# A change to a kernel

A Trainium2 kernel in Tile. Each change is traced through the code before it is run; then its result is given, and at the end why.

## The inputs

From the reference program:

~~~python
D_MODEL = 1024
BATCH = 1
SEQ = 512
DEPTH = 1
HEAD_DIM = 64
POOL_WINDOWS = (2, 4, 8, 16)
POOL_WIDTH = D_MODEL // 4
POOL_GROUP = POOL_WIDTH // len(POOL_WINDOWS)
RWKV_WIDTH = 3 * D_MODEL // 8
RWKV_HEADS = RWKV_WIDTH // HEAD_DIM
DECAY_LORA = 64
ICLR_LORA = 64
GATE_LORA = 128
VRES_LORA = 32
RWKV_GN_EPS = 64e-5
RWKV_COLS = 3 * RWKV_WIDTH + DECAY_LORA + ICLR_LORA + GATE_LORA
MLSTM_WIDTH = D_MODEL - POOL_WIDTH - RWKV_WIDTH
MLSTM_HEADS = MLSTM_WIDTH // HEAD_DIM
MLSTM_CONV = 4
MLSTM_CHUNK = 64
MLSTM_COLS = 4 * MLSTM_WIDTH + 2 * MLSTM_HEADS
D_MIX = POOL_WIDTH + RWKV_WIDTH + MLSTM_WIDTH
D_IN = POOL_WIDTH + RWKV_COLS + MLSTM_COLS
N_EXPERTS = 32
TOP_K = 4
D_FF = D_MODEL
SWIGLU_LIMIT = 7.0
SWIGLU_ALPHA = 1.702
MOE_BLOCK = 256
LN_EPS = 1e-5
DEEPNORM_ALPHA = (2 * DEPTH) ** 0.25
DEEPNORM_BETA = (8 * DEPTH) ** -0.25
kernel_name = 'hybrid_pool_rwkv7_mlstm_moe_deepnorm'
F32 = jnp.float32
~~~

The reference program's inputs, by name, type and shape:

~~~text
x: float32 [1, 512, 1024]
w_in: float32 [1, 1024, 3212]
pool_w: float32 [1, 4, 64, 64]
pool_scale: float32 [1, 256]
rwkv_mu: float32 [1, 1408]
rwkv_w0: float32 [1, 384]
rwkv_w2: float32 [1, 64, 384]
rwkv_a0: float32 [1, 384]
rwkv_a2: float32 [1, 64, 384]
rwkv_g2: float32 [1, 128, 384]
rwkv_kk_scale: float32 [1, 384]
rwkv_ka: float32 [1, 384]
rwkv_rk: float32 [1, 6, 64]
rwkv_lnx_g: float32 [1, 384]
rwkv_lnx_b: float32 [1, 384]
rwkv_v0: float32 [0, 384]
rwkv_v1: float32 [0, 1024, 32]
rwkv_v2: float32 [0, 32, 384]
mlstm_conv_w: float32 [1, 4, 768]
mlstm_conv_b: float32 [1, 768]
mlstm_b_i: float32 [1, 6]
mlstm_b_f: float32 [1, 6]
mlstm_norm_g: float32 [1, 384]
w_out: float32 [1, 1024, 1024]
ln1_g: float32 [1, 1024]
ln1_b: float32 [1, 1024]
router_w: float32 [1, 1024, 32]
router_b: float32 [1, 32]
w_gate_up: float32 [1, 32, 1024, 2048]
b_gate_up: float32 [1, 32, 2048]
w_down: float32 [1, 32, 1024, 1024]
b_down: float32 [1, 32, 1024]
ln2_g: float32 [1, 1024]
ln2_b: float32 [1, 1024]
~~~

## The kernel

This version passes the check below. Parts that the changes do not touch are left out, as marked.

~~~python
import math
from contextlib import ExitStack
import numpy as np
import concourse.bass as bass
import concourse.tile as tile
from concourse import mybir
import concourse._compat as _compat
def _warn_once_fixed(msg, *args, **kwargs):
    kwargs.pop("level", None)
_compat.warn_once_per_call_stack = _warn_once_fixed
_compat.log.warn_once_per_call_stack = _warn_once_fixed
try:
    bass.log.warn_once_per_call_stack = _warn_once_fixed
# ... lines 14 to 18 left out
I32 = mybir.dt.int32
U32 = mybir.dt.uint32
AF = mybir.ActivationFunctionType
OP = mybir.AluOpType
AX = mybir.AxisListType
PSUM = bass.MemoryType.PSUM
DRAM = bass.MemoryType.DRAM
T, D, NT, NK = 512, 1024, 4, 8
NE, FF = 32, 1024
KAPPA = math.exp(-0.5)
ALPHA = 2.0 ** 0.25
CAP = 96
OB = 104
PADROWS = 128
CONST_W = {}
def _consts():
    P = np.arange(128)
    cols = {}
    cols["ident"] = np.eye(128)
    strict = (P[:, None] < P[None, :]).astype(np.float64)
    incl = (P[:, None] <= P[None, :]).astype(np.float64)
    cols["mask2"] = np.concatenate([strict, incl], 1)
    cols["mneg"] = np.where(incl > 0, 0.0, -30000.0)
    cols["bd1"] = (P[:, None] // 64 == P[None, :] // 64).astype(np.float64)
    sel = np.zeros((128, 3, 128))
# ... lines 44 to 46 left out
    cols["sel"] = sel.reshape(128, 384)
    rc = np.zeros((128, 2, 16))
    rp = np.zeros((128, 2))
    for j in range(2):
        for h in range(2):
            w = (2, 4, 8, 16)[2 * j + h]
            rc[64 * h:64 * h + 64, j, :] = 1.0 / np.minimum(np.arange(16) + 1, w)
            rp[64 * h:64 * h + 64, j] = 1.0 / w
# ... lines 55 to 61 stand in the diff
    cols["bd2"] = (P[:, None] // 64 == np.arange(2)[None]).astype(np.float64)
    at, parts = {}, []
    n = 0
    for k, a in cols.items():
        at[k] = (n, a.shape[1])
        n += a.shape[1]
        parts.append(a)
    return np.concatenate(parts, 1).astype(np.float32), at
# ... lines 70 to 78 left out
WC = 520
class Trunk:
    def __init__(self, ctx, tc, a):
        self.ctx, self.tc, self.nc, self.a = ctx, tc, tc.nc, a
    def setup(self):
        nc, tc, a = self.nc, self.tc, self.a
        self.cp = cp = self.ctx.enter_context(tc.tile_pool(name="const", bufs=1))
        self.dp = self.ctx.enter_context(tc.tile_pool(name="dram", bufs=1, space=DRAM))
        self.ident = cp.tile([128, 128], F32, name="ident")
        nc.scalar.dma_start(self.ident, a["consts"][:, 0:128])
        self.C = cp.tile([128, CONSTS.shape[1] - 128], F32, name="cst")
        nc.scalar.dma_start(self.C, a["consts"][:, 128:])
        self.c = {k: self.C[:, o - 128:o - 128 + n] for k, (o, n) in CAT.items() if k != "ident"}
        self.wd = self.dp.tile([6, T], F32, name="wd")
        self.tab = self.dp.tile([NE * 512, 2], F32, name="tab")
        self.hd = self.dp.tile([T + PADROWS, D], F32, name="hd")
        self.yd = self.dp.tile([T + PADROWS, D], F32, name="yd")
    def params(self):
        nc, a, cp = self.nc, self.a, self.sp
        prow = cp.tile([NPR, 128], F32, name="prow")
        for key, src in (("mu", a["rwkv_mu"]), ("w0", a["rwkv_w0"]), ("a0", a["rwkv_a0"]),
# ... lines 100 to 102 left out
            s = bass.AP(tensor=src.tensor, offset=src.offset, ap=[[128, n], [1, 128]])
            nc.scalar.dma_start(prow[PAT[key]:PAT[key] + n], s)
        p = self.bank()
        nc.tensor.transpose(p[:, :NPR], prow, self.ident[:NPR, :NPR])
        self.pc = cp.tile([128, NPR], F32, name="pcol")
        nc.vector.tensor_copy(self.pc, p[:, :NPR])
        self.omm = cp.tile([128, 11], F32, name="omm")
        nc.vector.tensor_scalar(self.omm, self.col("mu", 0, 11), -1.0, 1.0, OP.mult, OP.add)
        self.half = cp.tile([128, 9], F32, name="half")
        for i, key in enumerate(("w0", "a0", "ka")):
            nc.vector.tensor_scalar(self.half[:, 3 * i:3 * i + 3], self.col(key, 0, 3), 0.5, None, OP.mult)
    def slot(self, tag, name, dt=F32):
        n, bufs = SLOTS[tag]
        return (self.vp if tag == "v" else self.gp).tile([128, n], dt, name=name, tag=tag, bufs=bufs)
    def col(self, key, j, n=1):
        return self.pc[:, PAT[key] + j:PAT[key] + j + n]
    def bank(self, tag="ps"):
        return self.ps.tile([128, 512], F32, name=tag, tag=tag, bufs=4 if tag == "ps" else 2)
    def split(self, src, hi, lo, eng=None):
        nc = self.nc
        nc.scalar.activation(hi, src, AF.Copy)
        return (eng or nc.vector).tensor_tensor(lo, src, hi, OP.subtract)
    def wtiles(self, k, n):
        return [self.wp.tile([128, WC], dt, name=nm, tag=nm, bufs=self.wbufs[nm])[:, :k * n].rearrange("p (k c) -> p k c", k=k)
                for nm, dt in (("wraw", F32), ("whi", F32R), ("wlo", F32R))]
    def bcast(self, t, src, n):
        return self.nc.scalar.dma_start(t, bass.AP(tensor=src.tensor, offset=src.offset, ap=[[0, 128], [1, n]]))
    def load_x(self):
        nc = self.nc
        self.xhi = [self.slot("x", f"xhi{q}", F32R)[:, :2048].rearrange("p (k t) -> p k t", k=4) for q in range(2)]
        self.xlo = [self.slot("x", f"xlo{q}", F32R)[:, :2048].rearrange("p (k t) -> p k t", k=4) for q in range(2)]
        xs = [None] * NT
        for half in range(2):
            c = slice(512 * half, 512 * half + 512)
            for i in range(NT):
                if half == 0 and i % 2 == 0:
                    x = self.slot("t", f"xraw{i}")
# ... lines 140 to 142 left out
        for k in range(NK):
            p = self.bank()
            for i in range(NT):
                nc.tensor.transpose(p[:, i * 128:(i + 1) * 128], xs[i][:, k * 128:(k + 1) * 128], self.ident)
            self.split(p, self.xhi[k // 4][:, k % 4], self.xlo[k // 4][:, k % 4])
    def load_w(self, c0, n, m, eng=None):
        src = self.a["w_in"].rearrange("(k p) c -> p k c", p=128)
        out = []
        for q in range(0, NK, m):
            raw, hi, lo = self.wtiles(m, n)
            self.nc.sync.dma_start(raw, src[:, q:q + m, c0:c0 + n])
            self.split(raw, hi, lo, eng)
# ... lines 155 to 167 left out
    def ml_vo(self):
        nc = self.nc
        s = self.sV1 = self.slot("t", "V1")
        self.V1 = s[:, :1560].rearrange("p (i h v) -> p i h v", i=NT, h=6)
        nc.gpsimd.memset(self.V1[:, :, :, 64:65], 1.0)
        s = self.slot("t", "so")
# ... lines 174 to 176 left out
        for q in range(3):
            w = self.load_w(2432 + 256 * q, 256, 2, nc.gpsimd)
            ps = [self.bank("pi" if i < 2 else "pm") for i in range(NT)]
            for k in range(NK):
                hi, lo = w[k]
                for i in range(NT):
                    t = slice(i * 128, i * 128 + 128)
# ... lines 184 to 187 left out
            for i in range(NT):
                p, V = ps[i], self.V1[:, i]
                v4 = lambda x: x.rearrange("p (h v) -> p h v", v=64)
                if q == 0:
                    nc.scalar.activation(V[:, 0:4, 0:64], v4(p[:, :256]), AF.Copy)
                elif q == 1:
                    nc.scalar.activation(V[:, 4:6, 0:64], v4(p[:, 0:128]), AF.Copy)
# ... lines 195 to 200 left out
    def ml_qk(self, js):
        nc = self.nc
        if 0 in js:
            self.cv = self.slot("v", "cv")
            qs, ks = self.sqk = self.slot("v", "qs"), self.slot("v", "ks")
            self.q2 = [qs[:, j * 512:j * 512 + 512] for j in range(3)]
            self.k2 = [ks[:, j * 512:j * 512 + 512] for j in range(3)]
        for j in js:
            p = self.inproj_T(1664 + 128 * j)
            x, th = (self.cv[:, (j % 2) * 1024 + 512 * z:(j % 2) * 1024 + 512 * z + 512] for z in range(2))
            nc.scalar.activation(x, p, AF.Identity, bias=self.col("cb", j), scale=self.col("cw", 18 + j))
            for s in range(1, 4):
                nc.vector.scalar_tensor_tensor(x[:, s:], p[:, :T - s], self.col("cw", 6 * (3 - s) + j), x[:, s:], OP.mult, OP.add)
            nc.scalar.activation(th, x, AF.Tanh, scale=0.5)
            nc.vector.scalar_tensor_tensor((self.q2 if j < 3 else self.k2)[j % 3], th, 1.0, x, OP.add, OP.mult)
    def ml_gates(self):
        nc = self.nc
        raw, hi, lo = self.wtiles(NK, 38)
        src = self.a["w_in"].rearrange("(k p) c -> p k c", p=128)
        bias = self.sp.tile([38, 1], F32, name="gbias")
        nc.gpsimd.memset(raw, 0.0)
        for o, c0, b in ((0, 3200, "mlstm_b_i"), (32, 3206, "mlstm_b_f")):
            nc.sync.dma_start(raw[:, :, o:o + 6], src[:, :, c0:c0 + 6])
            b = self.a[b]
            nc.scalar.dma_start(bias[o:o + 6], bass.AP(tensor=b.tensor, offset=b.offset, ap=[[1, 6], [1, 1]]))
# ... lines 226 to 244 left out
        nc.scalar.activation(ab, ab, AF.Exp, scale=-1.0)
        nc.scalar.activation(ab, ab, AF.Ln, bias=1.0)
# ... lines 247 to 283 left out
        nc.sync.dma_start(DW, bass.AP(tensor=self.wd.tensor, offset=self.wd.offset + i * 128, ap=[[0, 128], [T, 6], [1, 128]]))
# ... lines 285 to 364 left out
    def head_norm(self, src, dst, eps):
        nc, sm = self.nc, self.sp
        st = sm.tile([128, 6, 6], F32, name="bst", bufs=2)
# ... lines 368 to 377 left out
    def pool(self):
# ... lines 379 to 386 left out
        for j in range(2):
# ... lines 388 to 392 left out
            for step in range(2 + 2 * j):
                rows = slice(64, 128) if step == 1 + 2 * j else slice(0, 128)
# ... lines 395 to 412 left out
        nc.scalar.activation(dst, p, AF.Copy, scale=self.omm[:, j:j + 1])
# ... lines 414 to 437 left out
        self.rt = [sv[:, 1536:2048], sb[:, 1536:2048]]
# ... lines 439 to 456 left out
    def rwkv_prep(self, j):
# ... lines 458 to 464 left out
        kt, at, bt, u = s1[:, 0:512], s1[:, 1548:2060], nr, kk
# ... lines 466 to 476 left out
        nc.scalar.activation(E, cs, AF.Exp, scale=-KAPPA)
        nc.scalar.activation(Ei, cs, AF.Exp, scale=KAPPA)
# ... lines 479 to 499 left out
        rt = self.rt[j]
# ... lines 501 to 530 left out
    def rwkv_scores(self, j):
        nc, c = self.nc, self.c
        at, bt, kt, cj = self.pj[j]
        rt = self.rt[j]
        for i in range(NT):
            ti = slice(i * 128, i * 128 + 128)
            tm = self.sp.tile([128, 2, 2, 128], F32, name="mkv", tag="mkv", bufs=2)
            mab, mrb, yrk, _ = self.M[i]
            for hh in range(2):
                hd = 2 * j + hh
                rows = slice(64 * hh, 64 * hh + 64)
# ... lines 542 to 550 left out
            for hh in range(2):
                hd = 2 * j + hh
# ... lines 553 to 557 left out
    def rwkv_base(self):
        nc = self.nc
        sa, sb = self.slot("t", "ba"), self.slot("t", "bb")
# ... lines 561 to 566 left out
        for i in range(NT):
            for q in range(4):
                b = slice(32 * q, 32 * q + 32)
                src, dst = self.M[i][0][b, :, b], v24(dc)[b, 6 * i:6 * i + 6]
                nc.scalar.activation(dst, src, AF.Copy)
# ... lines 572 to 577 left out
        for t in range(31):
            v = pr[:, :(t + 1) * (31 - t)].rearrange("p (j s) -> p j s", j=t + 1)
            nc.vector.tensor_tensor(v, xb[:, 0:t + 1, t].unsqueeze(2).to_broadcast([96, t + 1, 31 - t]),
                                    mb[:, t, t + 1:].unsqueeze(1).to_broadcast([96, t + 1, 31 - t]), OP.mult)
# ... lines 582 to 587 left out
    def after(self, ins, what, how=mybir.DependencyClass.NoSync):
        self.tc.add_manual_dep(ins.ins, what.ins.name, mybir.DependencyInfo(how, mybir.DependencyReason.DATA),
                               reason="storage")
    def rwkv_base_out(self):
        nc = self.nc
        xtc, xc = self.base_out
        self.XT, self.X = [], []
        sx = self.slot("x", "X")
# ... lines 596 to 598 left out
        for q2 in range(2):
            s1 = self.slot("x", "XT")
            self.after(nc.gpsimd.memset(s1[:, :1536], 0.0), self.m_ins)
            for ii in range(2):
                i = 2 * q2 + ii
                XT = s1[:, ii * 768:ii * 768 + 768].rearrange("p (h t) -> p h t", h=6)
                X = sx[:, i * 384:i * 384 + 384].rearrange("p (h t) -> p h t", h=6)
                for q in range(4):
                    b = slice(32 * q, 32 * q + 32)
                    nc.scalar.activation(XT[b, :, b], xtc[b, 6 * i:6 * i + 6], AF.Copy)
                    if q < 2:
                        nc.vector.tensor_copy(X[b, :, b], xc[b, 6 * i:6 * i + 6])
                self.XT.append(XT)
                self.X.append(X)
        self.yb = sx
        p = self.bank()
        for i in range(NT):
            nc.tensor.transpose(p[:, i * 128:i * 128 + 128], self.bonT[:, i * 128:i * 128 + 128], self.ident)
        nc.scalar.activation(self.bon, p.rearrange("p (i j h) -> p i j h", i=NT, j=4)[:, :, 0:3, 0:2], AF.Copy)
    def rwkv_inv(self, i):
        nc = self.nc
        X, XT, M, R = self.X[i], self.XT[i], self.M[i][0], self.R[i]
# ... lines 621 to 626 left out
        for b in (0, 64):
            lo, hi = slice(b, b + 32), slice(b + 32, b + 64)
# ... lines 629 to 636 left out
            if b == 0:
# ... lines 638 to 640 left out
                nc.scalar.activation(X[hi, :, 0:32], p2[hi, :192].rearrange("p (h s) -> p h s", h=6), AF.Copy)
            nc.vector.tensor_copy(XT[lo, :, hi], p[lo, :192].rearrange("p (h s) -> p h s", h=6))
        lo, hi = slice(0, 64), slice(64, 128)
        p = self.bank()
        for h in range(6):
            nc.tensor.matmul(p[hi, h * 64:h * 64 + 64], M[lo, h, hi], X[lo, h], start=True, stop=True)
# ... lines 647 to 654 left out
        for g in range(2):
# ... lines 656 to 658 left out
            else:
                nc.scalar.activation(W[:, :, 3 * g:3 * g + 3], src, AF.Copy)
        p = self.bank()
        for j in range(3):
            nc.tensor.transpose(p[:, j * 128:j * 128 + 128], W[:, 0, 2 * j:2 * j + 2], self.ident)
        self.inv_ins = nc.vector.tensor_copy(AT, p[:, :384].rearrange("p (j t) -> p j t", j=3))
        return W, AT, U, R.rearrange("p h c -> p (h c)")
    def rwkv_chain(self, i, st, w):
# ... lines 667 to 671 left out
        else:
            p = self.bank()
            for j in range(3):
                nc.tensor.matmul(p[:, j * 128:j * 128 + 128], AT[:, j], st[:, j], start=True, stop=True)
            nc.vector.tensor_tensor(U, p[:, :384].rearrange("p (h v) -> p h v", h=6), W[:, 1], OP.add)
        sn = None
        if i < NT - 1:
            sn = self.Sb[i % 2]
            if i:
                for hh in range(2):
                    r = slice(64 * hh, 64 * hh + 64)
                    nc.vector.tensor_tensor(self.SF[r], self.H[r, :, i], st[r, :, r], OP.add)
# ... lines 684 to 686 left out
            for hh in range(2):
                r = slice(64 * hh, 64 * hh + 64)
                src = self.SF[r] if i else self.H[r, :, 0]
                nc.vector.tensor_tensor(self.SF[r], p[r, :384].rearrange("p (j v) -> p j v", j=3)[:, :, r], src, OP.add)
                nc.vector.tensor_tensor(sn[r, :, r], self.SF[r], self.Fs[r, :, i].unsqueeze(2).to_broadcast([64, 3, 64]), OP.mult)
        py = self.bank()
        for j in range(3):
            if i:
                nc.tensor.matmul(py[:, j * 128:j * 128 + 128], self.rt[j][:, i * 128:i * 128 + 128], st[:, j], start=True, stop=False)
# ... lines 696 to 700 left out
    def rwkv_post(self, i, w):
# ... lines 702 to 707 left out
        nc.scalar.activation(g, p[:, :384], AF.Copy)
        bon = self.bon[:, i].rearrange("p j h -> p (j h)")
        nc.gpsimd.tensor_tensor(v6(b), v6(self.Vt[:, i]), bon.unsqueeze(2).to_broadcast([128, 6, 64]), OP.mult)
# ... lines 711 to 715 left out
        nc.vector.tensor_tensor(yf, yf, b, OP.add)
        return yf
    def prod3(self, o, x, w, first, last):
        nc = self.nc
        nc.tensor.matmul(o, x[0], w[0], start=first, stop=False)
        nc.tensor.matmul(o, x[0], w[1], start=False, stop=False)
        nc.tensor.matmul(o, x[1], w[0], start=False, stop=last)
# ... lines 723 to 728 stand in the diff
            for t in ([slice(i * 128, i * 128 + 128) for i in range(NT)] if k == 0 else [slice(0, 512)]):
                src = self.M[t.start // 128][3] if k == 0 else self.yp if k == 1 else self.mm[:, k - 5]
                self.after(nc.scalar.activation(hi[:, t], src, AF.Copy), self.ml_ins)
                nc.gpsimd.tensor_tensor(lo[:, t], src, hi[:, t], OP.subtract)
            mix[k] = (hi, lo)
        self.res = []
        for q in range(2):
            s = self.slot("x", f"res{q}")
            for j in range(2):
# ... lines 738 to 741 left out
                self.res.append(r)
        for half in range(2):
            c0 = 512 * half
            ps = [self.bank("pi" if i < 2 else "pm") for i in range(NT)]
            for k in (0, 1, 5, 6, 7):
                raw, hi, lo = self.wtiles(1, 512)
                nc.sync.dma_start(raw[:, 0], self.a["w_out"][k * 128:k * 128 + 128, c0:c0 + 512])
                self.split(raw, hi, lo, nc.gpsimd)
                for i in range(NT):
                    t = slice(i * 128, i * 128 + 128)
                    self.prod3(ps[i], [z[:, t] for z in mix[k]], [hi[:, 0], lo[:, 0]], k == 0, k == 7)
            for i in range(NT):
                r = self.res[i][:, c0:c0 + 512]
                self.gate_ins = nc.vector.scalar_tensor_tensor(r, r, ALPHA, ps[i], OP.mult, OP.add)
    def out_second_weights(self):
        nc = self.nc
        s = [self.slot("x" if q < 2 else "t", f"wo{q}", F32R) for q in range(3)]
        self.wo = [[(s[q][:, 512 * z:512 * z + 512], s[q][:, 1024 + 512 * z:1536 + 512 * z]) for z in range(2)] for q in range(3)]
        for z in range(2):
            for q, k in enumerate((2, 3, 4)):
                raw = self.wp.tile([128, WC], F32, name="wraw", tag="wraw", bufs=self.wbufs["wraw"])[:, :512]
                nc.sync.dma_start(raw, self.a["w_out"][k * 128:k * 128 + 128, 512 * z:512 * z + 512])
                hi, lo = self.wo[q][z]
                self.after(nc.scalar.activation(hi, raw, AF.Copy), self.gate_ins)
                nc.gpsimd.tensor_tensor(lo, raw, hi, OP.subtract)
        s = self.slot("t", "ln1")
        self.lng, self.lnb = s[:, 0:1024], s[:, 1024:2048]
        for t, n in ((self.lng, "ln1_g"), (self.lnb, "ln1_b")):
            src = self.a[n]
            d = nc.scalar.dma_start(t, bass.AP(tensor=src.tensor, offset=src.offset, ap=[[0, 128], [1, D]]))
# ... lines 772 to 780 stand in the diff
        nc = self.nc
        st = sm.tile([128, 2, 6], F32, name="lst", bufs=2)
        mv = sm.tile([128, 8], F32, name="lmv", bufs=2)
        for q in range(2):
            nc.vector.bn_stats(st[:, q], r[:, 512 * q:512 * q + 512])
        nc.vector.bn_aggr(mv[:, 0:2], st)
        nc.vector.tensor_scalar(mv[:, 2:3], mv[:, 1:2], 1e-5, None, OP.add)
        self.rsqrt(mv[:, 3:4], mv[:, 2:3], mv[:, 4:5])
        nc.vector.scalar_tensor_tensor(mv[:, 5:6], mv[:, 0:1], -1.0, mv[:, 3:4], OP.mult, OP.mult)
        for q in range(2):
            c = slice(512 * q, 512 * q + 512)
            nc.scalar.activation(r[:, c], r[:, c], AF.Identity, bias=mv[:, 5:6], scale=mv[:, 3:4])
            nc.vector.tensor_tensor(r[:, c], r[:, c], g[:, c], OP.mult)
            (nc.gpsimd if q else nc.vector).tensor_tensor(r[:, c], r[:, c], b[:, c], OP.add)
# ... lines 795 to 801 stand in the diff
        t = slice(i * 128, i * 128 + 128)
        r = self.res[i]
        for half in range(2):
            cs = slice(512 * half, 512 * half + 512)
            p = self.bank("pi")
            for q in range(3):
                self.prod3(p, [z[:, q] for z in mr], self.wo[q][half], q == 0, q == 2)
            nc.vector.tensor_tensor(r[:, cs], p, r[:, cs], OP.add)
        self.layer_norm(sp, r, self.lng, self.lnb)
# ... lines 811 to 821 stand in the diff
                nc.tensor.transpose(p[:, k * 128:k * 128 + 128], r[:, (4 * q + k) * 128:(4 * q + k) * 128 + 128], self.ident)
            nc.scalar.activation(hT[:, 4 * q:4 * q + 4], p.rearrange("p (k t) -> p k t", k=4), AF.Copy)
        p = self.bank()
# ... lines 825 to 881 stand in the diff
        nc.gpsimd.memset(self.onesb, 1.0)
        self.trib = sp.tile([128, 128], BF, name="trib")
        nc.vector.tensor_copy(self.trib, c["mask2"][:, 0:128])
        m = sp.tile([128, NT, NE], F32, name="mk")
# ... lines 886 to 929 stand in the diff
        self.nchunk = 0
        self.mw = ctx.enter_context(tc.tile_pool(name="moe", bufs=1, reuse_waits="tile"))
        self.ring = ctx.enter_context(tc.tile_pool(name="ring", bufs=1, reuse_waits="tile"))
        self.mps = ctx.enter_context(tc.tile_pool(name="mps", bufs=1, space=PSUM))
    def moe_biases(self):
        nc, mw, b = self.nc, self.mw, self.a["b_gate_up"]
        raw = mw.tile([128, 2304], F32, name="glu")
        src = lambda q, w: bass.AP(tensor=b.tensor, offset=b.offset + 1024 * q, ap=[[2048, NE], [w, 1024 // w], [1, w]])
        for q in range(2):
            for s in range(2):
                nc.scalar.dma_start(raw[64 * s:64 * s + 64, 512 * q:512 * q + 512], src(q, 512))
            nc.scalar.dma_start(raw[:, 1024 + 256 * q:1280 + 256 * q], src(q, 256))
        hi = mw.tile([128, 1536], F32R, name="bhi")
        lo = mw.tile([128, 512], F32R, name="blo")
        nc.scalar.activation(hi, raw[:, 0:1536], AF.Copy)
        nc.vector.tensor_tensor(hi[64:128, 0:1024], raw[64:128, 0:1024], hi[64:128, 0:1024], OP.subtract)
        nc.vector.tensor_tensor(lo, raw[:, 1024:1536], hi[:, 1024:1536], OP.subtract)
        self.b0 = [hi[:, 0:512], hi[:, 512:1024]]
        self.b2 = [hi[:, 1024:1536], lo]
    def chunk(self):
# ... lines 950 to 954 left out
        else:
            w = self.slot(tag, "wc")[:, 0:2048]
        return w, (self.m_ins if tag == "r" else self.ring_ins) if self.nchunk <= 18 else None
    def load(self, dst, src, gate):
        i = self.nc.sync.dma_start(dst, src)
        if gate is not None:
            self.after(i, gate)
    def load_gu(self, e):
        out = []
        for k in range(NK):
            w, gate = self.chunk()
            self.load(w, self.a["w_gate_up"][e, k * 128:(k + 1) * 128], gate)
            out.append(w)
        return out
    def load_dn(self, e):
        out = []
        for k in range(0, NK, 2):
            w, gate = self.chunk()
            self.load(w.rearrange("p (k c) -> p k c", k=2), self.a["w_down"][e, k * 128:(k + 2) * 128].rearrange("(k p) c -> p k c", p=128), gate)
            out += [w[:, 0:1024], w[:, 1024:2048]]
        return out
    def expert_gather(self, e):
        x = self.mw.tile([128, D], F32, name="xg", bufs=2)
        self.nc.gpsimd.indirect_dma_start(out=x[0:CAP], out_offset=None, in_=self.hd,
                                          in_offset=bass.IndirectOffsetOnAxis(ap=self.gidx[:, e:e + 1], axis=0))
# ... lines 980 to 982 left out
    def expert_xT(self, e, x):
        nc = self.nc
        xT = self.mw.tile([128, NK, CAP], F32, name="xT", bufs=2)
        for q in range(2):
            p = self.tbank()
            for k in range(4):
                nc.tensor.transpose(p[:, k * CAP:k * CAP + CAP], x[0:CAP, (4 * q + k) * 128:(4 * q + k) * 128 + 128], self.ident[0:CAP, 0:CAP])
            nc.scalar.activation(xT[:, 4 * q:4 * q + 4], p[:, :4 * CAP].rearrange("p (k t) -> p k t", k=4), AF.Copy)
        sel = self.mw.tile([128, 2, 128], F32R, name="sel", bufs=2)
        nc.vector.tensor_scalar(sel[:, 0], self.c["bsel0"], 2.0 * e, None, OP.is_equal)
        nc.vector.tensor_scalar(sel[:, 1], self.c["bsel2"], 4.0 * e, None, OP.is_equal)
# ... lines 994 to 1013 left out
    def swiglu(self, p):
# ... lines 1015 to 1017 left out
        for o, n, g, l in ((0, 512, p[0], p[1]), (512, 256, p[2][:, 0:256], p[2][:, 256:512])):
            c = slice(o, o + n)
# ... lines 1020 to 1025 left out
    def swiglu_T(self, t):
        nc = self.nc
        aT = self.mw.tile([128, 6, 128], F32, name="aT", bufs=2)
        for z0, n in ((0, 4), (4, 2)):
            p = self.tbank()
            for z in range(n):
                nc.tensor.transpose(p[:, z * 128:z * 128 + 128], t[:, (z0 + z) * 128:(z0 + z) * 128 + 128], self.ident)
            nc.scalar.activation(aT[:, z0:z0 + n], p[:, 0:128 * n].rearrange("p (z t) -> p z t", z=n), AF.Copy)
        return aT
    def dn(self, e, aT, wd):
# ... lines 1036 to 1048 left out
        for g, p in enumerate((p0, p2)):
            n = 512 >> g
            o = self.mw.tile([128, n], F32, name=f"eo{g}")
            nc.scalar.activation(o, p, AF.Copy, scale=self.gate[:, g, e:e + 1])
            sts.append(nc.gpsimd.indirect_dma_start(out=self.yd.rearrange("t (c f) -> (t c) f", f=n),
                                                    out_offset=bass.IndirectOffsetOnAxis(ap=self.sidx[:, g, e:e + 1], axis=0),
                                                    in_=o, in_offset=None, compute_op=OP.add))
        self.tc.declare_no_dep(sts[1].ins, sts[0].ins, reason="rows of other slots")
# ... lines 1057 to 1059 left out
    def experts(self):
# ... lines 1061 to 1065 left out
        for e in range(NE):
# ... lines 1067 to 1069 left out
            for k in range(NK):
                self.gu_mm(p, k, t, w[k])
                if k == 3:
                    if e + 1 < NE:
# ... lines 1074 to 1076 left out
                    if e + 2 < NE:
# ... lines 1078 to 1083 left out
    def overflow(self):
        nc, tc = self.nc, self.tc
        most = nc.values_load(self.mxi[0:1, 0:1], min_val=0, max_val=T)
        with tc.If(most > CAP):
            with ExitStack() as ctx:
                pool = ctx.enter_context(tc.tile_pool(name="ov", bufs=1))
                wp = ctx.enter_context(tc.tile_pool(name="ovw", bufs=4))
# ... lines 1091 to 1101 stand in the diff
        tb = pool.tile([OB, 2], F32, name="otb")
        nc.sync.dma_start(tb, self.tab.rearrange("(e s) c -> e s c", e=NE)[de, s0:s0 + OB].rearrange("o s c -> (o s) c"))
        ti = pool.tile([OB, 1], I32, name="oti")
        nc.vector.tensor_copy(ti, tb[:, 0:1])
        x = pool.tile([OB, D], F32, name="ox")
        nc.gpsimd.indirect_dma_start(out=x, out_offset=None, in_=self.hd, in_offset=bass.IndirectOffsetOnAxis(ap=ti[:, 0:1], axis=0))
        bb = pool.tile([1, 2 * D], F32, name="obb")
        nc.sync.dma_start(bb, a["b_gate_up"][de])
        def flip(src, name):
            dst = pool.tile([128, NK, OB], F32, name=name)
            for q in range(2):
                p = ps.tile([128, 512], F32, name="otr", tag="otr", bufs=2)
                for k in range(4):
                    nc.tensor.transpose(p[:, k * OB:k * OB + OB], src[:, (4 * q + k) * 128:(4 * q + k) * 128 + 128], self.ident[0:OB, 0:OB])
                nc.vector.tensor_copy(dst[:, 4 * q:4 * q + 4], p[:, :4 * OB].rearrange("p (k t) -> p k t", k=4))
            return dst
        def product(xT, w, n, b):
            p = [ps.tile([OB, 512], F32, name=f"op{q}") for q in range(n // 512)]
            for k in range(NK):
                wt = wp.tile([128, 2 * D], F32, name="ow")[:, :n]
# ... lines 1122 to 1128 left out
        p = product(flip(x, "oxT"), a["w_gate_up"], 2 * D, bb)
        act = pool.tile([OB, D], F32, name="oact")
# ... lines 1131 to 1139 left out
        p = product(flip(act, "oaT"), a["w_down"], D, None)
        o = pool.tile([OB, D], F32, name="oo")
        for q in range(2):
            nc.vector.tensor_scalar(o[:, 512 * q:512 * q + 512], p[q], tb[:, 1:2], None, OP.mult)
        nc.gpsimd.indirect_dma_start(out=self.yd, out_offset=bass.IndirectOffsetOnAxis(ap=ti[:, 0:1], axis=0),
                                     in_=o, in_offset=None, compute_op=OP.add)
    def tail(self, out):
        nc, tc, a = self.nc, self.tc, self.a
        with tc.tile_pool(name="tail", bufs=1, reuse_waits="tile") as tp:
            g = tp.tile([128, D], F32, name="g2")
            b = tp.tile([128, D], F32, name="b2")
            self.bcast(g, a["ln2_g"], D)
            self.bcast(b, a["ln2_b"], D)
            for i in range(NT):
                t = slice(i * 128, i * 128 + 128)
                r = tp.tile([128, D], F32, name="yt", bufs=4)
                nc.sync.dma_start(r, self.yd[t])
                self.layer_norm(tp, r, g, b)
                (nc.scalar if i % 2 else nc.sync).dma_start(out[t], r)
def trunk(tc, a, out):
    nc = tc.nc
    with ExitStack() as ctx:
        t = Trunk(ctx, tc, a)
        t.setup()
        t.nring, t.wbufs = 1, dict(wraw=2, whi=3, wlo=3)
        with ExitStack() as c0:
            t.gp = c0.enter_context(tc.tile_pool(name="gp", bufs=1))
            with ExitStack() as c1:
                t.sp = c1.enter_context(tc.tile_pool(name="small", bufs=1))
                t.wp = c1.enter_context(tc.tile_pool(name="wp", bufs=1))
                t.vp = c1.enter_context(tc.tile_pool(name="vp", bufs=1))
                t.ps = c1.enter_context(tc.tile_pool(name="psum", bufs=1, space=PSUM))
# ... lines 1172 to 1189 left out
                st = None
                for i in range(NT):
                    st = t.rwkv_chain(i, st, w[i])
# ... lines 1193 to 1195 left out
                a, st = {}, None
                for i in range(NT + 2):
                    if i < NT:
                        a[i] = t.ml_scores(i)
                    if 0 < i <= NT:
                        st = t.ml_state(i - 1, a[i - 1], st)
                    if i > 1:
                        t.ml_out(i - 2, a[i - 2])
                m = [t.rwkv_post(i, w[i]) for i in range(NT)]
                t.out_first()
                t.out_second_weights()
                for i in range(NT + 1):
                    if i < NT:
                        t.out_second(i, m[i])
# ... lines 1210 to 1215 stand in the diff
        t.overflow()
        t.tail(out)
NAMES = ['x', 'w_in', 'pool_w', 'pool_scale', 'rwkv_mu', 'rwkv_w0', 'rwkv_w2', 'rwkv_a0', 'rwkv_a2', 'rwkv_g2',
         'rwkv_kk_scale', 'rwkv_ka', 'rwkv_rk', 'rwkv_lnx_g', 'rwkv_lnx_b', 'mlstm_conv_w', 'mlstm_conv_b',
         'mlstm_b_i', 'mlstm_b_f', 'mlstm_norm_g', 'w_out', 'ln1_g', 'ln1_b', 'router_w', 'router_b',
         'w_gate_up', 'b_gate_up', 'w_down', 'b_down', 'ln2_g', 'ln2_b']
def kernel(**inputs):
# ... lines 1223 to 1225 left out
    arrays = {n: np.ascontiguousarray(np.asarray(inputs[n])[0]) for n in NAMES}
    arrays["consts"] = CONSTS
    args = {n: nc.dram_tensor(n, a.shape, mybir.dt.from_np(a.dtype), kind="ExternalInput").ap() for n, a in arrays.items()}
    out = nc.dram_tensor("out", (T, D), F32, kind="ExternalOutput").ap()
# ... lines 1230 to 1232 left out
    return r.results[0]["out"].reshape(1, T, D)
~~~

## The check

Each version is built for the chip and then run in the instruction-level simulator with its race detector on. The run must end, and the outputs must be finite and agree with the reference within bounds. A version can fail by a data race, a semaphore race, a deadlock, NaN or inf, wrong values, a read of memory that it has not written, or a refusal by the build. The simulator fills memory that was never written with NaN and refuses most reads of bytes that still belong to an earlier tile. Tile gives a tile its slot at its first write; tiles of one tag take their slots in the order in which the code first writes them, while other ready work may be reordered; a deadlock over slots is found when the kernel is built. The race detector takes semaphore waits and drains, with what follows from them, as order. Queue order serves between TensorE's matmuls and transposes, except in the row-tile case below; on another engine it does not order a compute instruction's write after an earlier compute instruction's read, whatever the distance. It also counts as data races, when nothing orders them, two engines on one PSUM bank and 32-partition quadrant, reads included; two matmuls from different row tiles of one tiling mode into one bank and quadrant; and two Pool instructions in which different Q7 cores both read or both write the same 16 partitions, the cores being counted from each operand's start partition. A wait on an engine's compute instruction covers its earlier compute instructions. Most reads of SBUF or PSUM bytes last written under another tensor's name are refused, padding included.

## Change 1, to the kernel above

~~~diff
--- before.py
+++ after.py
@@ -55,7 +55,9 @@
     cols["rc"] = rc.reshape(128, 32)
     cols["rp"] = rp
     cols["iota32"] = np.tile(np.arange(32)[None], (128, 1))
-    cols["tok"] = P[:, None] + 128 * np.arange(4)[None]
+    cols["iota96"] = np.tile(np.arange(CAP)[None], (128, 1))
+    cols["tok"] = P[:, None] + 128 * np.arange(4)[None] - T
+    cols["pad"] = T + P[:, None]
     cols["cq"] = np.stack([P // 64, P // 32], 1)
     cols["bsel0"] = P[:, None] % 64 - P[None, :] // 64
     cols["bsel2"] = P[:, None] - P[None, :] // 32
@@ -723,6 +725,7 @@
     def out_first(self):
         nc = self.nc
         sl = [self.slot("v", f"mix{q}", F32R) for q in range(3)]
+        self.bdn = sl[2][:, 1024:2048]
         mix = {}
         for n, k in enumerate((0, 1, 5, 6, 7)):
             hi, lo = (sl[z // 4][:, z % 4 * 512:z % 4 * 512 + 512] for z in (2 * n, 2 * n + 1))
@@ -772,9 +775,13 @@
             self.after(d, self.gate_ins)
         self.rw = self.sp.tile([128, NK, NE], F32, name="rw")
         nc.scalar.dma_start(self.rw, self.a["router_w"].rearrange("(k p) e -> p k e", p=128))
-        self.bdn = self.sp.tile([128, 256], F32, name="bdn")
         b = self.a["b_down"]
-        nc.scalar.dma_start(self.bdn, bass.AP(tensor=b.tensor, offset=b.offset, ap=[[256, 4], [D, NE], [1, 256]]))
+        for q in range(2):
+            raw = self.wp.tile([128, WC], F32, name="wraw", tag="wraw", bufs=self.wbufs["wraw"])[0:96, :512]
+            nc.scalar.dma_start(raw, bass.AP(tensor=b.tensor, offset=b.offset + 512 * q, ap=[[0, 3], [D, NE], [1, 512]]))
+            hi = self.bdn[0:96, 512 * q:512 * q + 512]
+            nc.scalar.activation(hi, raw, AF.Copy)
+            nc.vector.tensor_tensor(hi[64:96], raw[64:96], hi[64:96], OP.subtract)
         self.rb = self.sp.tile([128, NE], F32, name="rb")
         self.bcast(self.rb, self.a["router_b"], NE)
     def layer_norm(self, sm, r, g, b):
@@ -795,7 +802,7 @@
     def out_second(self, i, mixr):
         nc, sp, c = self.nc, self.sp, self.c
         mr = [self.wp.tile([128, WC], F32R, name=nm, tag=nm, bufs=self.wbufs[nm])[:, :384].rearrange("p (k t) -> p k t", k=3) for nm in ("whi", "wlo")]
-        p = self.bank("pm")
+        p = self.bank()
         for k in range(3):
             nc.tensor.transpose(p[:, k * 128:k * 128 + 128], mixr[:, k * 128:k * 128 + 128], self.ident)
         self.split(p[:, :384].rearrange("p (k t) -> p k t", k=3), mr[0], mr[1])
@@ -811,11 +818,10 @@
         nc.scalar.dma_start(self.hd[t], r)
     def out_route(self, i):
         nc, sp, c = self.nc, self.sp, self.c
-        t = slice(i * 128, i * 128 + 128)
         r = self.res[i]
         s = self.slot("t", "hT")
         hT = s[:, 0:1024].rearrange("p (k t) -> p k t", k=NK)
-        ah = s[:, 1024:2048]
+        S = s[:, 1024:1408].rearrange("p (k s) -> p k s", k=4)
         for q in range(2):
             p = self.bank()
             for k in range(4):
@@ -825,57 +831,58 @@
         for k in range(NK):
             o = 32 * (k % 4)
             nc.tensor.matmul(p[o:o + 32, 0:128], self.rw[:, k], hT[:, k], start=(k < 4), stop=(k >= 4))
-        z = sp.tile([128, 2, 2, 128], F32, name="mkv", tag="mkv", bufs=2).rearrange("p a b c -> p (a b) c")
-        lt, oh, ge = z[:, 0], *(z[:, q].rearrange("p (k e) -> p k e", k=4) for q in (1, 2))
+        z = sp.tile([128, 2, 2, 128], F32, name="mkv", tag="mkv", bufs=2).rearrange("p a b c -> p (a b c)")
+        lt, oh, V = z[:, 0:128], (z[:, 128:256].rearrange("p (k e) -> p k e", k=4)), z[:, 256:512].rearrange("p (k c) -> p k c", k=4)
         nc.vector.tensor_copy(lt, p[:, 0:128])
         p = self.bank()
         nc.tensor.transpose(p[:, 0:128], lt, self.ident)
-        lg = sp.tile([128, NE], F32, name="lg", bufs=2)
+        lg = sp.tile([128, NE + 32], F32, name="lg", bufs=2)
+        v8, nm, sm, val, lg = lg[:, 32:40], lg[:, 40:41], lg[:, 41:42], lg[:, 44:48], lg[:, 0:32]
         nc.vector.reduce_sum(lg, p[:, 0:128].rearrange("p (c e) -> p e c", c=4), axis=AX.X)
         nc.vector.tensor_tensor(lg, lg, self.rb, OP.add)
-        v8 = sp.tile([128, 8], F32, name="v8", bufs=2)
         i8 = sp.tile([128, 8], U32, name="i8", bufs=2)
         nc.vector.max(v8, lg)
         nc.vector.max_index(i8, v8, lg)
-        rt = sp.tile([128, 32], F32, name="rt", bufs=4)
-        idx, ex, dest = rt[:, 0:4], rt[:, 4:8], rt[:, 8:12]
-        pay = rt[:, 16:24].rearrange("p (k c) -> p k c", k=4)
-        nm, sm = rt[:, 12:13], rt[:, 13:14]
+        idx, gate, dest = (self.ro[:, i, 4 * q:4 * q + 4] for q in range(3))
         nc.vector.tensor_copy(idx, i8[:, 0:4])
-        nc.vector.tensor_scalar(nm, v8[:, 0:1], -1.0, None, OP.mult)
-        nc.scalar.activation(ex, v8[:, 0:4], AF.Exp, bias=nm, accum_out=sm)
-        nc.vector.reciprocal(sm, sm)
-        nc.vector.tensor_scalar(pay[:, :, 1], ex, sm, None, OP.mult)
-        nc.vector.tensor_copy(pay[:, :, 0], c["tok"][:, i:i + 1].to_broadcast([128, 4]))
         nc.vector.tensor_tensor(oh, c["iota32"].unsqueeze(1).to_broadcast([128, 4, NE]), idx.unsqueeze(2).to_broadcast([128, 4, NE]), OP.is_equal)
         nc.vector.reduce_sum(self.mk[i], oh.rearrange("p k e -> p e k"), axis=AX.X)
         nc.vector.tensor_copy(self.mkb[i], self.mk[i])
-        nc.gpsimd.tensor_tensor(ge, oh, pay[:, :, 1].unsqueeze(2).to_broadcast([128, 4, NE]), OP.mult)
         p = self.bank()
         for ii in range(i):
             nc.tensor.matmul(p[:, :NE], self.onesb, self.mkb[ii], start=(ii == 0), stop=False)
         nc.tensor.matmul(p[:, :NE], self.trib, self.mkb[i], start=(i == 0), stop=True)
-        nc.vector.tensor_tensor(oh, oh, p[:, :NE].unsqueeze(1).to_broadcast([128, 4, NE]), OP.mult)
-        nc.vector.reduce_sum(dest, oh, axis=AX.X)
-        nc.vector.scalar_tensor_tensor(dest, idx, 512.0, dest, OP.mult, OP.add)
-        di = sp.tile([128, 4], I32, name="di", bufs=4)
-        nc.vector.tensor_copy(di, dest)
+        nc.vector.tensor_scalar(nm, v8[:, 0:1], -1.0, None, OP.mult)
+        nc.scalar.activation(gate, v8[:, 0:4], AF.Exp, bias=nm, accum_out=sm)
+        nc.vector.reciprocal(sm, sm)
+        nc.vector.tensor_scalar(gate, gate, sm, None, OP.mult)
+        nc.gpsimd.tensor_tensor(V[:, :, 32:64], oh, gate.unsqueeze(2).to_broadcast([128, 4, NE]), OP.mult)
+        nc.vector.tensor_tensor(V[:, :, 0:32], oh, p[:, :NE].unsqueeze(1).to_broadcast([128, 4, NE]), OP.mult)
+        nc.vector.reduce_sum(dest, V[:, :, 0:32], axis=AX.X)
+        nc.vector.tensor_tensor(S, c["iota96"].unsqueeze(1).to_broadcast([128, 4, CAP]), dest.unsqueeze(2).to_broadcast([128, 4, CAP]), OP.is_equal)
+        nc.vector.tensor_scalar(val, dest, -1.0, c["tok"][:, i:i + 1], OP.mult, OP.add)
+        nc.vector.tensor_tensor(V[:, :, 0:32], oh, val.unsqueeze(2).to_broadcast([128, 4, NE]), OP.mult)
+        p = self.bank()
         for k in range(4):
-            st = nc.gpsimd.indirect_dma_start(out=self.tab, out_offset=bass.IndirectOffsetOnAxis(ap=di[:, k:k + 1], axis=0),
-                                              in_=pay[:, k], in_offset=None)
-            for o in self.tabw:
-                self.tc.declare_no_dep(st.ins, o.ins, reason="rows of another slot")
-            self.tabw.append(st)
-        nc.vector.reduce_sum(lt[:, 0:NE], ge.rearrange("p k e -> p e k"), axis=AX.X)
-        nc.vector.tensor_copy(ge, lt[:, 0:NE].unsqueeze(1).to_broadcast([128, 4, NE]))
-        p = self.bank()
-        nc.tensor.transpose(p[:, 0:128], z[:, 2], self.ident)
-        nc.scalar.activation(lt, p[:, 0:128], AF.Copy)
-        for q in range(4):
-            p, k, f = self.bank(), slice(32 * q, 32 * q + 32), slice(256 * q, 256 * q + 256)
-            nc.tensor.matmul(p[:, 0:256], lt[k], self.bdn[k], start=True, stop=True)
-            nc.vector.scalar_tensor_tensor(ah[:, f], r[:, f], ALPHA, p[:, 0:256], OP.mult, OP.add)
-        nc.scalar.dma_start(self.yd[t], ah)
+            nc.tensor.matmul(p[0:CAP, 0:64], S[:, k], V[:, k], start=(k == 0), stop=(k == 3))
+        nc.vector.tensor_tensor(self.tt, p[0:CAP, 0:64], self.tt, OP.add)
+        nc.vector.reduce_sum(s[:, 0:NE], V[:, :, 32:64].rearrange("p k e -> p e k"), axis=AX.X)
+        nc.vector.tensor_copy(s[:, 32:96].rearrange("p (q e) -> p q e", q=2), s[:, 0:NE].unsqueeze(1).to_broadcast([128, 2, NE]))
+        self.init.append((r, s[:, 1024:2048], s[:, 0:96]))
+    def out_init(self, i):
+        nc = self.nc
+        r, ah, G = self.init[i]
+        p = self.bank()
+        nc.tensor.transpose(p[0:96, 0:128], G, self.ident)
+        GT = self.sp.tile([96, 128], F32R, name="GT", bufs=2)
+        nc.scalar.activation(GT, p[0:96, 0:128], AF.Copy)
+        nc.vector.tensor_tensor(GT[32:64], p[32:64, 0:128], GT[32:64], OP.subtract)
+        for q in range(2):
+            f = slice(512 * q, 512 * q + 512)
+            p = self.bank()
+            nc.tensor.matmul(p, GT, self.bdn[0:96, f], start=True, stop=True)
+            nc.vector.scalar_tensor_tensor(ah[:, f], r[:, f], ALPHA, p, OP.mult, OP.add)
+        nc.scalar.dma_start(self.yd[i * 128:i * 128 + 128], ah)
     def routing_setup(self):
         nc, sp, c = self.nc, self.sp, self.c
         self.onesb = sp.tile([128, 128], BF, name="onesb")
@@ -886,44 +893,37 @@
         mb = sp.tile([128, NT, NE], BF, name="mkb")
         self.mk = [m[:, i] for i in range(NT)]
         self.mkb = [mb[:, i] for i in range(NT)]
-        self.tabw = []
-        s = self.slot("t", "tabi")
-        v = s[0:NE, 0:1024].rearrange("p (s c) -> p s c", c=2)
-        nc.gpsimd.iota(v[:, :, 0], pattern=[[0, 4], [1, 128]], base=T, channel_multiplier=0, allow_small_or_imprecise_dtypes=True)
-        nc.gpsimd.memset(v[:, :, 1], 0.0)
-        nc.gpsimd.dma_start(self.tab.rearrange("(e s) c -> e (s c)", e=NE), s[0:NE, 0:1024])
-        nc.gpsimd.memset(s[:, 1024:2048], 0.0)
-        nc.gpsimd.dma_start(self.hd[T:T + PADROWS], s[:, 1024:2048])
-        nc.gpsimd.dma_start(self.yd[T:T + PADROWS], s[:, 1024:2048])
+        self.ro = self.cp.tile([128, NT, 12], F32, name="ro")
+        self.init = []
+        self.tt = sp.tile([CAP, 64], F32, name="tt")
+        nc.gpsimd.memset(self.tt, 0.0)
+        nc.vector.tensor_scalar(self.tt[:, 0:32], self.tt[:, 0:32], c["pad"][0:CAP], None, OP.add)
+        s = self.slot("t", "zero")
+        nc.gpsimd.memset(s[:, 0:1024], 0.0)
+        nc.gpsimd.dma_start(self.hd[T:T + PADROWS], s[:, 0:1024])
+        nc.gpsimd.dma_start(self.yd[T:T + PADROWS], s[:, 0:1024])
     def tables(self):
-        nc, sp, cp, c = self.nc, self.sp, self.cp, self.c
-        tt = sp.tile([NE, CAP, 2], F32, name="tt")
-        nc.scalar.dma_start(tt, self.tab.rearrange("(e s) c -> e s c", e=NE)[:, 0:CAP])
-        rep = self.slot("t", "rep")[0:NE, :640].rearrange("p (z t) -> p z t", z=5)
-        nc.vector.tensor_copy(rep[:, 0, 0:CAP], tt[:, :, 0])
-        for z in range(2):
-            nc.vector.tensor_copy(rep[:, 1 + z].rearrange("p (h t) -> p h t", h=2), tt[:, 0:64, z].unsqueeze(1).to_broadcast([NE, 2, 64]))
-            self.ring_ins = nc.vector.tensor_copy(rep[:, 3 + z].rearrange("p (c t) -> p c t", c=4), tt[:, 64:96, z].unsqueeze(1).to_broadcast([NE, 4, 32]))
-        p = self.bank()
-        for z in range(5):
-            n = 128 if z else CAP
-            nc.tensor.transpose(p[0:n, 32 * z:32 * z + 32], rep[:, z, 0:n], self.ident[:NE, :NE])
+        nc, cp, c = self.nc, self.cp, self.c
         self.gidx = cp.tile([CAP, NE], I32, name="gidx")
         self.sidx = cp.tile([128, 2, NE], I32, name="sidx")
         self.gate = cp.tile([128, 2, NE], F32, name="gate")
-        nc.vector.tensor_copy(self.gidx, p[0:CAP, 0:NE])
+        nc.vector.tensor_copy(self.gidx, self.tt[:, 0:32])
+        p = self.bank()
+        for g, n in enumerate((64, 32)):
+            for o in range(0, 128, n):
+                nc.tensor.matmul(p[o:o + n, 64 * g:64 * g + 64], self.ident[0:CAP, 64 * g:64 * g + n], self.tt, start=True, stop=True)
         for g in range(2):
-            o = 32 + 64 * g
+            o = 64 * g
             nc.vector.tensor_scalar(self.sidx[:, g], p[:, o:o + 32], 2.0 + 2 * g, c["cq"][:, g:g + 1], OP.mult, OP.add)
-            nc.vector.tensor_copy(self.gate[:, g], p[:, o + 32:o + 64])
+            self.ring_ins = nc.vector.tensor_copy(self.gate[:, g], p[:, o + 32:o + 64])
         p = self.bank()
         for i in range(NT):
             nc.tensor.matmul(p[:, :NE], self.onesb, self.mkb[i], start=(i == 0), stop=(i == NT - 1))
         self.cnti = cp.tile([128, NE], I32, name="cnti")
         nc.vector.tensor_copy(self.cnti, p[:, :NE])
-        mx = sp.tile([128, 1], F32, name="mx")
+        self.mxi = cp.tile([128, 1], I32, name="mxi")
+        mx = self.sp.tile([128, 1], F32, name="mx")
         nc.vector.reduce_max(mx, p[:, :NE], axis=AX.X)
-        self.mxi = cp.tile([128, 1], I32, name="mxi")
         nc.vector.tensor_copy(self.mxi, mx)
     def moe_pools(self, ctx):
         tc = self.tc
@@ -1091,11 +1091,27 @@
                 ps = ctx.enter_context(tc.tile_pool(name="ovp", bufs=1, space=PSUM))
                 one = pool.tile([1, OB], F32, name="one1")
                 nc.vector.memset(one, 1.0)
+                self.overflow_table(pool)
                 with tc.For_i(0, NE, 1) as e:
                     n = nc.values_load(self.cnti[0:1, bass.ds(e, 1)], min_val=0, max_val=T)
                     for b in range((T - CAP) // OB):
                         with tc.If(n > CAP + b * OB):
                             self.overflow_block(pool, wp, ps, one, e, CAP + b * OB)
+    def overflow_table(self, pool):
+        nc, c = self.nc, self.c
+        v = pool.tile([NE, 512, 2], F32, name="otab")
+        nc.gpsimd.iota(v[:, :, 0], pattern=[[0, 4], [1, 128]], base=T, channel_multiplier=0, allow_small_or_imprecise_dtypes=True)
+        nc.gpsimd.memset(v[:, :, 1], 0.0)
+        nc.sync.dma_start(self.tab.rearrange("(e s) c -> e s c", e=NE), v)
+        pay = pool.tile([128, NT, 4, 2], F32, name="opay")
+        at = pool.tile([128, NT, 4], I32, name="oat")
+        nc.vector.tensor_scalar(pay[:, :, :, 0], c["tok"].unsqueeze(2).to_broadcast([128, NT, 4]), float(T), None, OP.add)
+        nc.vector.tensor_copy(pay[:, :, :, 1], self.ro[:, :, 4:8])
+        nc.vector.scalar_tensor_tensor(at, self.ro[:, :, 0:4], 512.0, self.ro[:, :, 8:12], OP.mult, OP.add)
+        for i in range(NT):
+            for k in range(4):
+                nc.gpsimd.indirect_dma_start(out=self.tab, out_offset=bass.IndirectOffsetOnAxis(ap=at[:, i, k:k + 1], axis=0),
+                                             in_=pay[:, i, k], in_offset=None)
     def overflow_block(self, pool, wp, ps, one, e, s0):
         nc, a = self.nc, self.a
         de = bass.ds(e, 1)
@@ -1210,6 +1226,8 @@
                     if i:
                         t.out_route(i - 1)
                 t.tables()
+                for i in range(NT):
+                    t.out_init(i)
             with ExitStack() as c2:
                 t.moe_pools(c2)
                 t.experts()
~~~

### Trace

1. Hunks in order.
 - Constants: `iota96` (96 columns) and `pad` (1) are added, and `tok` is shifted by -T.
 - `out_first`: `self.bdn = sl[2][:, 1024:2048]`, part of a tag "v" tile.
 - `out_second_weights`: `b_down` is loaded three times over into 96 partitions, as a hi/lo pair.
 - `out_second`: its transpose bank moves from "pm" to "ps".
 - `out_route`: table scatters to DRAM are replaced by one-hot matmuls into `self.tt`. `S`, `V`, `G` and `ro` are new, and the `yd` write is deferred.
 - `out_init`: new, run four times after `tables`.
 - `routing_setup` and `tables`: `tt` [96,64] in SBUF; `ident` matmuls replicate it; `ring_ins` moves.
 - `overflow_table`: builds `tab` inside the If.

2. Are all columns of `sl[2]` free? `mix` uses z = 0..9 with `sl[z // 4]`, so `sl[2]` holds z = 8, 9 in columns 0:1024. `cv` of the same tag reaches column 1024 + 512 + 512 = 2048, so 1024:2048 exists and is disjoint.

3. `bdn` contents. The pattern `[[0, 3], [D, NE], [1, 512]]` fills partitions 32c + e with row e, for c = 0, 1, 2. `hi` is the rounded copy on 0:96; then `hi[64:96]` becomes raw minus hi. The result is hi, hi, lo. Both SBUF inputs start at partition 64, so their quadrants agree, and the outputs are F32R as in `split`. `raw` comes from the rotating "wraw" tag and its 0:96 rows are all written before the read.

4. `GT` against `bdn`. `G = s[:, 0:96]` is three copies of the gate row: 0:32 from the reduction, 32:96 from the broadcast copy. After the transpose, `GT` is rounded, and rows 32:64 become p minus GT. The rows are therefore hi, lo, hi against hi, hi, lo: hi·hi + lo·hi + hi·lo, the same three terms as `prod3`. The output is [128, 512] fp32, exactly one 2 KiB bank.

5. Routing arithmetic. `trib` is strict (k < m), so `dest` is an exclusive count. For i = 0 the only matmul has `start=(i == 0)`; for i = 3, three `onesb` products precede it. `val` is tok - T - dest. `tt[:, 0:32]` starts as T + slot. At slot = dest the sum is T + dest + tok - T - dest = tok; elsewhere the padding T + slot stays, inside the 128 padding rows since slot < 96. With dest ≥ 96, `S` is all zero and the entry is left for overflow. All are integers below 1024, so no rounding question arises. Gates land in columns 32:64, zero for padding.

6. Does anything overwrite V too early? `V[:, :, 0:32]` first holds oh × prefix, is reduced to `dest`, then receives oh × val, both on Vector; Pool writes only columns 32:64. Tile derives these read and write dependencies from the tile's accesses. Every column of V is written before the matmul. Only one input of each Vector instruction is in PSUM.

7. `lg` is now [128, 64]: lg 0:32, v8 32:40, nm 40, sm 41, val 44:48. The right side of that assignment is evaluated before `lg` is rebound. `z` is 512 wide: lt 128, oh 128, V 256 = 4 × 64. `S` needs 4 × 96 = 384 columns and has 1024:1408.

8. `tables`. For g = 0: n = 64, o = 0, 64; lhsT is `ident[0:96, 0:64]`, copying slots 0..63 to both halves. For g = 1: n = 32, o = 0, 32, 64, 96, copying slots 64..95. Outputs start at 0/32/64/96, the legal column positions. All use K = 96 from partition 0, so there is one row tile; sharing the bank among column tiles is allowed. Does the second start flag harm the first columns? The Trainium skill's PSUM page says `first_mm` clears only bits over the bank and written quadrants, not data; each product is a complete group, so columns 0:64 keep their values. Vector then reads columns 0:32 and 32:64 of each 64, matching tt.

9. Can slots of tag "t" deadlock? Each `hT` tile now lives until `out_init`. At `out_route(1)`, live tiles are wo2, ln1, hT0, hT1: four. wo2 and ln1 end with `out_second(3)`, which precedes `out_route(2)` in the code; at `out_route(3)` four hT tiles are needed. With fewer than four slots hT3 would wait on `out_init(0)`, whose "ps" bank follows route 3's banks in tag order: a cycle. The count in `SLOTS` is left out. The printed lines use V1 and so through the mLSTM part, and ba and bb in the base step, which suggests at least four if they overlap; the call order between them is left out. No failure can be shown.

10. "ps" banks: `out_second` now uses one of four, released after its split; its own products still use "pi". Each `out_init` uses three in sequence, and no bank is held across another's wait.

11. Reuse of `s`: `ah` covers S's columns and `G` covers hT's. Both writes come after the matmul reads through the same tile, so Tile adds the waits. `r` is held by the "x" tile res until the read. Expert chunks, gated by `ring_ins`, also need the slots released, so the earlier gate does not itself let a load overwrite them.

12. DRAM. The `yd` rows are written in `out_init` before `experts` accumulates; both name `self.yd`, a pool tile, so the order is tracked. `tab` is now written and read only inside the If. In `overflow_table`, the scatters follow the fill on the same tile, and `ro` lies in the persistent pool. `pay` restores tok by adding T. Shapes [128,4,4] agree.

13. Space. Small pool: -1024 (bdn) + 1024 (two GT) + 256 (lg) - 64 (v8) - 512 (rt) - 128 (di, each slot padded to 32 bytes) - 512 (tt, 768 to 256) = -960 bytes. The constant pool grows by 384 + 192 = 576, and this persists into the expert phase. The overflow pool grows by about 4.3 KB. Totals cannot be formed.

14. Weighing: no printed line shows a fault. The riskiest new access is the long-lived hT tile (step 9), whose slot count is unseen; the `s` reuse is closed by Tile's tracking of one tile. The forecast is that the version passes, with a slot deadlock or a space refusal as the residual risk.

Verdict before the run: it passes the check (chance of passing: 75 in 100).

### Result

The version passed the check.

## Why change 1 passed

A near version deadlocked:

~~~text
DeadlockException: Deadlock detected!
Tile wc_3931 (needed by I-3932, InstDMACopy from kernel.py::959) is waiting for a slot of tag 'r' of pool 'gp' (bufs=10); all of that tag's slots are held by wc_3838, wc_3840, wc_3842, wc_3844, wc_3846, wc_3848, wc_3850, wc_3852, wc_3909, wc_3911.
Tile mkv_3620 (needed by I-3621, InstTensorCopy from kernel.py::836) is waiting for a slot of tag 'mkv' (without tag= or offset=, a tile's tag is its name) of pool 'small' (bufs=2); all of that tag's slots are held by mkv_3397, mkv_3508.
If the tiles on a line above must be live at the same time, raise bufs= for their tag or give some of them another tag.
[cut]
~~~

From that version to this one:

~~~diff
--- before.py
+++ after.py
@@ -867,7 +867,7 @@
             nc.tensor.matmul(p[0:CAP, 0:64], S[:, k], V[:, k], start=(k == 0), stop=(k == 3))
         nc.vector.tensor_tensor(self.tt, p[0:CAP, 0:64], self.tt, OP.add)
-        nc.vector.reduce_sum(lt[:, 0:NE], V[:, :, 32:64].rearrange("p k e -> p e k"), axis=AX.X)
-        nc.vector.tensor_copy(lt[:, 32:96].rearrange("p (q e) -> p q e", q=2), lt[:, 0:NE].unsqueeze(1).to_broadcast([128, 2, NE]))
-        self.init.append((r, s[:, 1024:2048], lt[:, 0:96]))
+        nc.vector.reduce_sum(s[:, 0:NE], V[:, :, 32:64].rearrange("p k e -> p e k"), axis=AX.X)
+        nc.vector.tensor_copy(s[:, 32:96].rearrange("p (q e) -> p q e", q=2), s[:, 0:NE].unsqueeze(1).to_broadcast([128, 2, NE]))
+        self.init.append((r, s[:, 1024:2048], s[:, 0:96]))
     def out_init(self, i):
         nc = self.nc
~~~

The easiest place to break is what each route trip keeps alive until `out_init`. The code writes that call after all four `out_route` trips and `tables`, its "ps" banks follow theirs in tag order, and it reads `r, ah, G = self.init[i]`. Whatever tile holds `G` must therefore stay live for all four trips.

`z` has `tag="mkv", bufs=2`. In this version `z` is last read inside its own trip, through `V[:, :, 32:64]`, so two slots suffice. `G` is `s[:, 0:96]` in the tag "t" tile, which must live until `out_init` anyway for `ah`, `s[:, 1024:2048]`. Columns 0:96 belonged to `hT`, whose last readers are the router matmuls; tracking on that one tile orders the new write after them.

The near version put the sums in `lt`, a view of `z`, and appended `lt[:, 0:96]`. Two trips then filled both slots. The message shows this: `mkv_3620`, needed by an `InstTensorCopy` at line 836, `nc.vector.tensor_copy(lt, p[:, 0:128])` of the third trip, waits while `mkv_3397` and `mkv_3508` hold the slots. Their release needs `out_init`, which the code writes later. The wait of `wc_3931` for tag 'r' is likely downstream: its ten slots are held by earlier weight chunks, whose readers, the expert products, need the indices that `tables` makes (the early loads into tag 'r' are gated by `m_ins`, not by `ring_ins`). The rule, bufs slots per tag, comes from the message.

On a chip. No chip run of this version is shown, and a pass in the simulator leaves that open.

The trace in hindsight. The forecast was right. No step settled the real risk: step 11 names the reuse of `s` for `G` and closes it by tracking on one tile, but never notes that this keeps `z` out of `out_init`. The trace never checked the "mkv" lifetime against `bufs=2`; it put the deadlock doubt on tag "t" alone. Step 9's count of four live hT tiles at `out_route(3)`, hT0 to hT3, stands. Step 11's "gated by `ring_ins`" holds only for early chunks outside tag 'r'. Step 9 rested on the left-out `SLOTS` and step 13 on totals that cannot be formed; the pass settles both doubts for the build: no slot deadlock and no lack of space.

To carry over. When a change defers a read past a loop, count for each tile it reads how many trips stay live at once and compare that with the tag's `bufs`, including scratch tiles reached only through a view.
